# A change to a kernel

A Trainium2 kernel in raw Bass. Each change is traced through the code before it is run; then its result is given, and at the end why.

## The inputs

From the reference program:

~~~python
D_MODEL = 2048
BATCH = 1
SEQ = 128
DEPTH = 2
DEC_BATCH = 1
DEC_SEQ = 128
PAST_LEN = 128
GRID_W = 64
N_MIXERS = 2
N_HEADS = 16
HEAD_DIM = D_MODEL // N_HEADS
NA_ROWS_MAX = 8
NA_COLS = 16
RPB_R = 2 * NA_ROWS_MAX - 1
RPB_C = 2 * NA_COLS - 1
S5_CH = 16
S5_GROUPS = D_MODEL // S5_CH
S5_P = 64
Q_BLOCK = 128
EPS = 1e-6
DT_MIN = 0.001
DT_MAX = 0.1
kernel_name = "hybrid_na_s5_prefix_denoise_step"
_drawn_inputs = setup_inputs
def setup_inputs(seed: int = 0) -> dict:
    key = jax.random.key(seed)
    ks = jax.random.split(key, 32)
    f32 = jnp.float32
    d = D_MODEL
    sd = d ** -0.5
    def nrm(k, shape, s=1.0):
        return jax.random.normal(k, shape, f32) * s
    n_idx = jnp.arange(S5_P, dtype=f32)
    return {
        "x_prompt": nrm(ks[0], (BATCH, SEQ, d)),
        "x_sample": nrm(ks[1], (DEC_BATCH, DEC_SEQ, d)),
        "cache_l0_k": nrm(ks[2], (DEC_BATCH, PAST_LEN, N_HEADS, HEAD_DIM)),
        "cache_l0_v": nrm(ks[3], (DEC_BATCH, PAST_LEN, N_HEADS, HEAD_DIM)),
        "state_l1_s5": nrm(ks[4], (DEC_BATCH, 2, 2, S5_GROUPS, S5_P), 0.5),
        "c": nrm(ks[5], (DEC_BATCH, d)),
        "c_ctx": nrm(ks[6], (d,)),
        "l0_norm_g": 1.0 + nrm(ks[7], (d,), 0.1),
        "l0_w_ada": nrm(ks[8], (d, 3 * d), 0.5 * sd),
        "l0_b_ada": nrm(ks[9], (3 * d,), 0.01),
        "l0_w_in": nrm(ks[10], (d, 4 * d), sd),
        "l0_rpb": nrm(ks[11], (N_HEADS, RPB_R, RPB_C), 0.1),
        "l0_w_out": nrm(ks[12], (d, d), sd),
        "l1_norm_g": 1.0 + nrm(ks[13], (d,), 0.1),
        "l1_w_ada": nrm(ks[14], (d, 3 * d), 0.5 * sd),
        "l1_b_ada": nrm(ks[15], (3 * d,), 0.01),
        "l1_w_in": nrm(ks[16], (d, 2 * d), sd),
        "l1_a_re": -0.5 + nrm(ks[17], (2, S5_GROUPS, S5_P), 0.01),
        "l1_a_im": jnp.pi * n_idx + nrm(ks[18], (2, S5_GROUPS, S5_P), 0.01),
        "l1_log_dt": jax.random.uniform(ks[19], (2, S5_GROUPS), f32,
                                        minval=math.log(DT_MIN), maxval=math.log(DT_MAX)),
        "l1_b_re": nrm(ks[20], (2, S5_GROUPS, S5_P, S5_CH), (2.0 * S5_CH) ** -0.5),
        "l1_b_im": nrm(ks[21], (2, S5_GROUPS, S5_P, S5_CH), (2.0 * S5_CH) ** -0.5),
        "l1_c_re": nrm(ks[22], (2, S5_GROUPS, S5_CH, S5_P), (2.0 * S5_P) ** -0.5),
        "l1_c_im": nrm(ks[23], (2, S5_GROUPS, S5_CH, S5_P), (2.0 * S5_P) ** -0.5),
        "l1_d": nrm(ks[24], (d,)),
        "l1_w_glu": nrm(ks[25], (d, d), sd),
        "l1_b_glu": nrm(ks[26], (d,), 0.01),
        "l1_w_out": nrm(ks[27], (d, d), sd),
        "final_norm_g": 1.0 + nrm(ks[28], (d,), 0.1),
    }
def setup_inputs(seed=0):
    import zlib
    import numpy as np
    out = dict(_drawn_inputs(seed))
    spreads = {}
    factors = {'cache_l0_k': 2.937,
     'l0_b_ada': 4.257,
     'l0_rpb': 64.0,
     'l1_b_ada': 3.047,
     'l1_a_re': 20.615,
     'l1_b_glu': 64.0,
     'l1_c_re': 3.219,
     'l1_c_im': 3.234}
    for name, (base, spread) in spreads.items():
        noise = np.random.default_rng([zlib.crc32(name.encode()), seed]).standard_normal(out[name].shape)
        drawn = base * np.exp(spread * noise) if base else spread * noise
        out[name] = __import__('jax').numpy.asarray(drawn.astype(out[name].dtype))
    for name, factor in factors.items():
        out[name] = (out[name] * factor).astype(out[name].dtype)
    return out
~~~

## The kernel

This version passes the check below. Parts that the changes do not touch are left out, as marked.

~~~python
import math
from contextlib import ExitStack
import concourse.bass as bass
from concourse import mybir
import numpy as np
F32 = mybir.dt.float32
F32R = mybir.dt.float32r
ALU = mybir.AluOpType
ACT = mybir.ActivationFunctionType
AX = mybir.AxisListType.X
P = 128
D = 2048
KT = D // P
NS = 2
BN = 512
CK = 4
NCK = KT // CK
# ... lines 18 to 22 left out
NEG = -1e30
S5G, S5P, S5C = 128, 64, 16
CH = 4
NCH = P // CH
# ... lines 27 to 33 left out
B_IN0, B_OUT0, B_IN1, B_GLU, B_OUT1, B_END = 0, 16, 20, 28, 32, 36
A_EARLY = 8
UB = 2 * NCK
NU = B_END * UB
AHEAD = 3
# ... lines 39 to 46 stand in the diff
ROUND = 1.5 * 2.0 ** 23
# ... lines 48 to 55 stand in the diff
B_PAIR = B_GLU
ORDER_AT = tuple(UB * (B_IN1 + 1 + w) + 4 for w in range(NW))
# ... lines 58 to 81 left out
Y_AT = tuple(x + (4 if w < 2 else 3) for w, x in enumerate(HY_AT))
X_AT = {226: 3, 230: 4, 231: 5, 234: 6, 235: 7}
# ... lines 84 to 93 stand in the diff
    return next(((w, k - x) for w, x in enumerate(starts) if 0 <= k - x < n), None)
def quarters_at(starts, k):
# ... lines 96 to 104 stand in the diff
    return a % 12 >= 8
def fins(b):
    return sum(1 + is_gate(ada_beside(x)) for x in range(b) if ada_beside(x) is not None)
def fin_bank(b):
    return 4 if b == B_IN1 else 7
def ada_order(b):
    return sum(ada_beside(x) is not None for x in range(b))
def build(nc, d):
    with ExitStack() as ctx:
# ... lines 114 to 118 left out
        raw = at("raw", [P, 4, CK * BN], 0)
        whi = at("whi", [P, 4, 2, BN], 32 * K, F32R)
        wlo = at("wlo", [P, 4, 2, 2, BN], 0, F32R)
        araw = at("araw", [P, 2, CK * BN], 64 * K)
        xhi = at("xhi", [P, KT, NS, P], 80 * K, F32R)
        xlo = at("xlo", [P, KT, NS, P], 96 * K, F32R)
        X = at("X", [P, NS, D], 112 * K)
        gate = at("gate", [P, NS, D], 128 * K)
        WA = at("WA", [P, NS, D], 144 * K)
# ... lines 128 to 140 left out
        adasb = at("adasb", [P, 2, BN], m + 10 * K)
# ... lines 142 to 148 left out
        bias_b = at("bias_b", [P, BN], ar + 14 * K)
        kc_b = at("kc_b", [P, BN], ar + 16 * K)
        vc_b = at("vc_b", [P, BN], ar + 18 * K)
# ... lines 152 to 185 left out
        ps = ctx.enter_context(nc.psum_tensor("ps", [P, 8, BN], F32))
        band_d = nc.dram_tensor("band_scratch", (NW, 4, 4, 2, S5C, NDL * S5C), F32).ap()
        bt_d = nc.dram_tensor("btab_scratch", (NW, P, NR * 2 * P), F32).ap()
        ct_d = nc.dram_tensor("ctab_scratch", (NW, P, 4, 2 * CH * GQ * S5C), F32).ap()
        u_d = nc.dram_tensor("u_scratch", (NS * P, D), F32).ap()
# ... lines 191 to 193 left out
        s_const, s_pole, s_x = sem("const_in"), sem("poles_in"), sem("x_in")
        s_parb, s_parc = sem("b_params_in"), sem("c_params_in")
        s_raw = [sem(f"raw_in{i}") for i in range(4)]
        s_araw = [sem(f"araw_in{i}") for i in range(2)]
        s_hi, s_lo, s_wused = sem("w_hi"), sem("w_lo"), sem("w_used")
        s_ada0, s_ada1 = sem("ada_early_used"), sem("ada_used")
        s_cz, s_cond, s_adasb = sem("cond_zero"), sem("cond_ready"), sem("ada_sb")
        s_adaE, s_adaEout = sem("ada_early_fin"), sem("ada_early_out")
        s_adafin, s_adaout, s_bg = sem("ada_fin"), sem("ada_out"), sem("bgate_in")
        s_evA, s_evV = sem("acc_evacuated_act"), sem("acc_evacuated_dve")
        s_tp, s_taff, s_xhi, s_xlo = sem("t_pe"), sem("t_affine"), sem("x_hi"), sem("x_lo")
# ... lines 205 to 207 left out
        s_btm, s_btT, s_bs = sem("b_table"), sem("b_tr"), sem("b_staged")
# ... lines 209 to 211 left out
        s_band, s_bandsb, s_bandd, s_bandout = sem("band_pe"), sem("band_sb"), sem("band_d"), sem("band_stored")
        s_attin, s_kvout = sem("att_in"), sem("kv_out")
        s_qT, s_qTsb, s_kT, s_kTsb = sem("qT_pe"), sem("qT_sb"), sem("kT_pe"), sem("kT_sb")
        s_sc, s_sub, s_prob = sem("scores"), sem("scores_shifted"), sem("probs")
        s_pT, s_pTsb, s_pv, s_og = sem("pT_pe"), sem("pT_sb"), sem("pv"), sem("gated_o")
        s_x2in, s_stat, s_rstd, s_xn = sem("x_again"), sem("square_sums"), sem("rstd"), sem("x_normed")
# ... lines 218 to 234 left out
        def wait_evacuated(eng, b):
            if b < B_OUT0:
                eng.wait_ge(s_evA, NS * (b + 1))
            elif b < B_IN1:
                eng.wait_ge(s_evV, NS * (b - B_OUT0 + 1))
            elif b < B_GLU:
# ... lines 241 to 246 stand in the diff
                n[0] += 1
# ... lines 248 to 251 left out
        def _(sp):
# ... lines 253 to 262 stand in the diff
                        sp.wait_ge(s_bsout[half], 16 * NQ)
                    sp.wait_ge(s_ctout, 16 * NQ)
                    sp.wait_ge(s_bandout, 128 * NW)
                if n >= 4:
# ... lines 267 to 287 stand in the diff
                            sp.wait_ge(s_ada1, n - 1)
                        sp.dma_start(araw[:, n % 2], d["wada"][ada_beside(b), :, c]).then_inc(s_araw[n % 2], 16)
            for c in range(NCK):
                sp.wait_ge(s_fin, c + 1)
                cols = slice(c * BN, (c + 1) * BN)
                sp.dma_start(d["y"][:, :, cols].rearrange("s p c -> p s c"), X[:, :, cols]).then_inc(s_out, 16)
            sp.wait_ge(s_out, 64)
        @block.gpsimd
        def _(pool):
# ... lines 297 to 345 left out
            def store_bands(w):
                pool.wait_ge(s_bandd, 4 * (w + 1))
                for j in range(4):
                    for e in range(2):
                        p0 = 32 * j + 16 * e
                        pool.dma_start(band_d[w, :, j, e].rearrange("q c k -> c q k"),
# ... lines 352 to 384 stand in the diff
                pool.dma_start(X[:, st], d["x"][st]).then_inc(s_x2in, 16)
            quarter(12)
            for i in range(1, 4):
                quarter(12 + i)
                pool.wait_ge(s_adaout, 16 + 2 * i)
                gate_bias(4 + i)
            store_bands(NW - 1)
            for half in range(2):
                pool.wait_ge(s_bsout[half], 16 * NQ)
# ... lines 394 to 476 left out
        def _(pe):
            mm = nc.tensor.matmul
            tr = nc.tensor.transpose
            def ada_chunk(bank, rhs, c):
                for j in range(CK):
                    last = mm(ps[32 * j:32 * j + 32, bank], cT32[:, c * CK + j], rhs[:, j * BN:(j + 1) * BN],
                              start=c == 0, stop=c == NCK - 1)
                return last
            def ada_columns(a, out):
                for i in range(4):
                    last = mm(out[:, 2 * i:2 * i + 2], adasb[:, a % 2, i * P:(i + 1) * P], sel2[:],
                              start=True, stop=True)
# ... lines 489 to 501 stand in the diff
                    for half in range(2):
# ... lines 503 to 512 stand in the diff
                                if n >= 1:
                                    pe.wait_ge(s_bandd, n)
                            for r in range(2):
                                for ri in range(2):
                                    c0 = (2 * r + ri) * P
                                    src = bt[:, ri, 4 * half + 2 * r:4 * half + 2 * r + 2].rearrange("p e c -> p (e c)")
                                    last = tr(ps[:, 5 + half, c0:c0 + P], src, ident[:])
                            last.then_inc(s_btT, 1)
                    if k == units[3]:
# ... lines 522 to 527 stand in the diff
                            for ri in range(2):
                                for j in range(4):
                                    lhs = (bbf, bbb)[half][:, ri, 2 * j:2 * j + 2].rearrange("p e c -> p (e c)")
                                    j0 = (0, 2)[half]
                                    rhs = ce[:, ri, j0:j0 + CH].rearrange("p s (j e) c -> p e s j c", e=2)[:, :, :, j]
                                    out = ps[32 * j:32 * j + 32, 5, half * P:(half + 1) * P]
# ... lines 534 to 545 stand in the diff
                if i in (0, 2):
                    pe.wait_ge(s_xn, 4 * (i // 2) + g // 2 + 1)
                if i == 3:
# ... lines 549 to 559 stand in the diff
                if b in STAGES:
                    pe.wait_ge(s_xlo, TG * STAGES.index(b) + u + 1)
# ... lines 562 to 574 stand in the diff
                for st in range(NS):
                    for h in range(HB):
                        last = tr(ps[:, dst_bank + st, h * P:(h + 1) * P], src[:, st, h * P:(h + 1) * P], ident[:])
# ... lines 578 to 595 stand in the diff
                    pe.wait_ge(s_bs, 2 * (3 * hb + 3))
                    pe.wait_ge(s_attin, 48 * (hb + 1))
                    pe.wait_ge(s_adaout, fins(b))
# ... lines 599 to 622 left out
            def modulation(b, u):
                a0 = ada_beside(b - 1)
                a1 = ada_beside(b)
                if a0 is not None and u == 2:
                    pe.wait_ge(s_adasb, A_EARLY + ada_order(b))
                    if fins(b - 1) > 0:
                        pe.wait_ge(s_adaout, fins(b - 1))
                    if b % 4 == 3 and b < B_OUT0:
                        pe.wait_ge(s_sub, 3 * (b // 4 + 1))
                    elif 4 <= b < B_OUT0:
                        pe.wait_ge(s_pTsb, 3 * (b // 4))
                    if is_gate(a0):
                        last = mm(ps[:, fin_bank(b)], selbc[:, 0], adasb[:, a0 % 2], start=True, stop=True)
                    else:
                        last = ada_columns(a0, ps[:, fin_bank(b)])
                    last.then_inc(s_adafin, 1)
                if a0 is not None and u == 4 and is_gate(a0):
                    pe.wait_ge(s_adaout, fins(b - 1) + 1)
                    mm(ps[:, fin_bank(b)], selbc[:, 1], adasb[:, a0 % 2], start=True, stop=True).then_inc(s_adafin, 1)
                if a1 is not None and u % 4 == 3:
                    for c in (u // 2 - 1, u // 2):
# ... lines 644 to 650 stand in the diff
                if w == 0:
                    pe.wait_ge(s_adaout, fins(B_END))
# ... lines 653 to 699 left out
            def s5_beside(k):
# ... lines 701 to 706 left out
                if k == Y_AT[NW - 1] + 4:
                    pe.wait_ge(s_scan, NW)
                    pe.wait_ge(s_ysb, 4 * NW)
# ... lines 710 to 715 stand in the diff
                    pe.wait_ge(s_og, 8)
                if u == 0 and b == B_IN1:
                    pe.wait_ge(s_bandd, NQ)
                    pe.wait_ge(s_bs, 2 * NQ)
                if u == 0 and b == B_GLU:
# ... lines 721 to 727 stand in the diff
                    transposed(stage(k), g)
                unit(k, b, u)
# ... lines 730 to 735 stand in the diff
        def _(act):
            af = nc.scalar.activation
            act.wait_ge(s_const, 16 * 6)
            act.wait_ge(s_cz, 1)
            af(cT32[:, :, 0:NS], condT[:], ACT.Silu).then_inc(s_cond, 1)
            def square_sums(src, c, junk, before):
                for st in range(NS):
                    if before + st > 0:
                        act.wait_ge(s_stat, before + st)
                    af(junk(st), src[:, st, c * BN:(c + 1) * BN], ACT.Square,
                       accum_out=stat[:, 24 + NS * c + st:25 + NS * c + st]).then_inc(s_stat, 1)
            def junk_bank(st):
# ... lines 748 to 750 left out
            def scale_rows(i, src, dst):
                act.wait_ge(s_rstd, 2 * i + 1)
                af(stat[:, 8 * i + 4:8 * i + 6], stat[:, 8 * i + 2:8 * i + 4], ACT.Sqrt).then_inc(s_stat, 1)
                act.wait_ge(s_rstd, 2 * i + 2)
                for c in range(NCK):
                    cols = slice(c * BN, (c + 1) * BN)
                    for st in range(NS):
                        last = af(dst[:, st, cols], src[:, st, cols], ACT.Copy, scale=stat[:, 8 * i + 6 + st:8 * i + 7 + st])
                    last.then_inc(s_xn, 1)
            act.wait_ge(s_pole, 16 * 3)
            af(tmp[:, 3], tmp[:, 0], ACT.Exp).then_inc(s_exp, 1)
            act.wait_ge(s_ang, 1)
# ... lines 763 to 771 stand in the diff
                    for half in range(2):
                        if k == units[1] + half:
                            if n >= 1:
                                act.wait_ge(s_bsout[half], 16 * n)
                            act.wait_ge(s_btT, 2 * n + half + 1)
                            af(bs[:, half].rearrange("p x c -> p (x c)"), ps[:, 5 + half], ACT.Copy).then_inc(s_bs, 1)
                            c0 = (n % 4 * 2 + half) * BN
                            act.wait_ge(s_bs, 2 * n + half + 1)
                            act.dma_start(bt_d[n // 4, :, c0:c0 + BN], bs[:, half].rearrange("p x c -> p (x c)")).then_inc(s_bsout[half], 16)
                    if k == units[3]:
# ... lines 782 to 784 left out
                        bank = ps[:, 5]
# ... lines 786 to 806 stand in the diff
                act.wait_ge(s_tp, n + 1)
                done = TG // 2 * (i // 2) + g // 2 + 1
# ... lines 809 to 827 stand in the diff
                    if j == 0:
                        act.wait_ge(s_qT, hb)
                    elif j == 1:
# ... lines 831 to 836 left out
                        act.wait_ge(s_og, 2 * hb)
# ... lines 838 to 851 stand in the diff
                if (j, u) == (3, 1):
                    for i in range(3):
                        act.wait_ge(s_sub, 3 * hb + i + 1)
                        af(pr[:, i], pr[:, i], ACT.Exp).then_inc(s_prob, 1)
# ... lines 856 to 861 left out
            def s5_ordered(w):
# ... lines 863 to 865 left out
                for e in range(2):
                    dst = u2p[:].rearrange("p v (e t c) -> p v e t c", e=2, t=CH)[:, :, e]
                    af(dst, u2[:, :, e].rearrange("p t (v c) -> p v t c", c=S5C), ACT.Copy).then_inc(s_u2p, 1)
            def s5_transposed(w, i):
                act.wait_ge(s_uT, 2 * w + i + 1)
                dst = utf[:, w].rearrange("p (g v) m -> p v g m", g=2)[:, 4 * i:4 * i + 4]
# ... lines 872 to 902 left out
            def s5_outputs(w, q):
# ... lines 904 to 908 left out
                dst = ys[:, :, 64 * q:64 * q + 64].rearrange("p t (r c) -> p t r c", r=4)
# ... lines 910 to 917 left out
            def s5_beside(k):
# ... lines 919 to 929 left out
                if k == Y_AT[NW - 1] + 4:
# ... lines 931 to 959 stand in the diff
                        if w >= 2:
                            act.wait_ge(s_ubout[w % 2], 32 * (w // 2))
                        for st in range(NS):
                            af(ub[w % 2][:, st], ps[:, 2 * (b % 2) + st], ACT.Copy).then_inc(s_evA, 1)
# ... lines 964 to 974 left out
                    if b == B_IN1 - 1:
                        act.wait_ge(s_stat, 17)
                        scale_rows(1, X, WA)
                    if B_GLU <= b < B_OUT1:
                        for st in range(NS):
                            n = NS * (b - B_GLU) + st
                            act.wait_ge(s_evV, NS * (B_IN1 - B_OUT0) + n + 1)
# ... lines 982 to 988 stand in the diff
            scale_rows(2, X, WA)
        @block.vector
        def _(dve):
# ... lines 992 to 1106 left out
            def shift_or_scale(src, lay, a0, kt0, nk, done):
                nb = (nk + 3) // 4
                for isc in range(2):
                    a = a0 + 4 * isc
                    if src[isc] is None:
                        continue
                    val = src[isc]
                    bias = bT[:, a:a + nb].rearrange("p a i -> p (a i)").unsqueeze(2).to_broadcast([P, nk, NS])
                    if isc == 0:
                        last = tt(shT[:, lay, kt0:kt0 + nk], val, bias, ALU.add)
                    else:
                        t = modt[:, 0:nk * NS].rearrange("p (k s) -> p k s", s=NS)
                        seq(tt(t, val, bias, ALU.add))
# ... lines 1120 to 1134 stand in the diff
                lay = i // 2
                dve.wait_ge(s_tp, n + 1)
# ... lines 1137 to 1149 stand in the diff
            def over_keys(x):
                return x.unsqueeze(2).to_broadcast([P, HB, P])
# ... lines 1152 to 1180 left out
            def modulation(b, u):
                a0 = ada_beside(b - 1)
                if a0 is None or not (u == 3 or u == 5 and is_gate(a0)):
                    return
                part = (u - 3) // 2
                dve.wait_ge(s_adafin, fins(b - 1) + part + 1)
                i = a0 % 4
                if is_gate(a0):
                    dve.wait_ge(s_bg, 16 * (4 * (a0 // 12) + i + 1))
                    if a0 >= 12:
                        wait_evacuated(dve, b - 1)
                    tt(gate[:, part, i * BN:(i + 1) * BN], ps[:, fin_bank(b)], bgate[:], ALU.add).then_inc(s_adaout, 1)
                else:
                    val = ps[:, fin_bank(b), 0:4 * NS].rearrange("p (k s) -> p k s", s=NS)
                    scale = a0 % 12 >= 4
                    shift_or_scale((None, val) if scale else (val, None), a0 // 12, a0 - 4 * scale, 4 * i, 4, s_adaout)
# ... lines 1197 to 1229 left out
            def s5_beside(k):
                for due in SCAN.get(k, ()):
                    scan(*due)
# ... lines 1233 to 1249 stand in the diff
                    if w == 0:
                        wait_evacuated(dve, B_GLU - 1)
                    dve.wait_ge(s_yin[w], 16)
# ... lines 1253 to 1261 stand in the diff
                            dve.wait_ge(s_x2in, 32)
                        residual(b, 0, pr)
                    if b == B_IN1 - 1:
                        mean_squares(1)
                    if B_GLU <= b < B_OUT1:
                        c0 = (b - B_GLU) * BN
                        dve.wait_ge(s_wused, k + 1)
# ... lines 1269 to 1277 left out
                        for st in range(NS):
                            n = NS * (b - B_GLU) + st
                            dve.wait_ge(s_gsig, n + 1)
                            g_ = WA[:, st, c0:c0 + BN]
                            tt(g_, g_, tg[:, 2 + st], ALU.mult).then_inc(s_g, 1)
                    if b == B_OUT1:
# ... lines 1284 to 1290 stand in the diff
                                modulated(i, g)
                        for g in range(AHEAD):
                            low(i, g)
            mean_squares(2)
            for c in range(NCK):
                cols = slice(c * BN, (c + 1) * BN)
# ... lines 1297 to 1342 left out
    bias = np.where(ok[None], i["l0_rpb"][:, dr, dc], f(NEG))
# ... lines 1344 to 1350 left out
    st = i["state_l1_s5"][0].reshape(2, 2, NW, 2, NR, S5P)
# ... lines 1352 to 1369 left out
~~~

## The check

Each version is built for the chip and then run in the instruction-level simulator with its race detector on. The run must end, and the outputs must be finite and agree with the reference within bounds. A version can fail by a data race, a semaphore race, a deadlock, NaN or inf, wrong values, a read of memory that it has not written, or a refusal by the build. The simulator fills memory that was never written with NaN and refuses most reads of bytes that still belong to an earlier tile.

## Change 1, to the kernel above

~~~diff
--- before.py
+++ after.py
@@ -39,8 +39,10 @@
 TG = KT // 2
 STAGES = (B_IN0, B_OUT0, B_IN1, B_GLU, B_OUT1)
 def table_units(n):
+    if n < 3:
+        return ((4, 6, 8, 10, 11), (12, 14, 14, 19, 20), (17, 21, 21, 27, 28))[n]
     if n < 12:
-        steps = ((1, 3, 4, 7, 8), (11, 14, 15, 17, 18), (18, 21, 22, 27, 28))[n % 3] if n else (4, 6, 7, 9, 10)
+        steps = ((1, 3, 4, 7, 8), (11, 14, 15, 17, 18), (18, 21, 22, 27, 28))[n % 3]
         return tuple(UB * 4 * (n // 3) + u for u in steps)
     steps = ((2, 5, 6, 8, 9), (9, 11, 12, 14, 15), (16, 18, 19, 21, 22), (23, 25, 26, 28, 29))[n - 12]
     return tuple(UB * B_OUT0 + u for u in steps)
@@ -48,8 +50,8 @@
 TWO_PI_HI = 6.28125
 TWO_PI_LO = 2 * math.pi - TWO_PI_HI
 def ada_beside(b):
-    if 0 <= b < 12:
-        return 8 + b
+    if 2 <= b < 14:
+        return 8 + b - 2
     if B_OUT0 <= b < B_OUT0 + 4:
         return 20 + b - B_OUT0
     return None
@@ -84,10 +86,15 @@
 YZ_AT = (230, 231, 235, 236)
 BT_FROM = 84
 def place(k):
-    j = k - UB * B_PAIR
-    if 0 <= j < 2 * UB:
-        return B_PAIR + j // 2 % 2, 2 * (j // 4) + j % 2
+    for first in (B_IN0, B_PAIR):
+        j = k - UB * first
+        if 0 <= j < 2 * UB:
+            return first + j // 2 % 2, 2 * (j // 4) + j % 2
     return k // UB, k % UB
+def w_slot(g):
+    if g < 8:
+        return g % 2, g // 2 + 1
+    return ((g + 2) % 4, 8 + (g - 8) // 4 + 1) if g % 4 < 2 else ((g + 2) % 4, 4 + (g - 10) // 4 + 1)
 def c_slot(n):
     return (n % 2, n // 2 + 1) if n < 8 else (n % 4, n // 4 + (3 if n % 4 < 2 else -1))
 def s5_at(starts, n, k):
@@ -96,9 +103,15 @@
     return [(w, q) for w, x in enumerate(starts) for q in range(4) if x + (q // 2 if w == NW - 1 else q) == k]
 def ahead(k):
     b, u = k // UB, k % UB
+    if k < 2 * UB:
+        return ()
     if b in (B_PAIR, B_PAIR + 1):
         return (X_AT[k],) if k in X_AT else ()
     return (u + AHEAD,) if b in STAGES and u + AHEAD < TG else ()
+def q_at(hb):
+    return (1, 3) if hb else (2, 1)
+def k_at(hb):
+    return (2, 3) if hb else (2, 2)
 def stage(k):
     return max(i for i, b in enumerate(STAGES) if UB * b <= k)
 def is_gate(a):
@@ -241,6 +254,11 @@
                 eng.wait_ge(s_evA, NS * (B_OUT0 + b - B_IN1 + 1))
             else:
                 eng.wait_ge(s_evV, NS * (B_IN1 - B_OUT0 + b - B_GLU + 1))
+        def x_bank(n):
+            return 5 + (n % 2 if n < TG else n % 3)
+        def early_slot(e):
+            i = e % 4
+            return (raw[:, 2 + i], s_raw[2 + i]) if i < 2 else (araw[:, i - 2], s_araw[i - 2])
         def chain(eng, s):
             n = [0]
             def mark(ins):
@@ -253,10 +271,6 @@
             for name, dst in (("condT", condT), ("ident", ident), ("selbc", selbc),
                               ("sel2", sel2), ("bT", bT), ("gT", gT)):
                 sp.dma_start(dst[:], d[name]).then_inc(s_const, 16)
-            for e in range(A_EARLY * NCK):
-                if e >= 4:
-                    sp.wait_ge(s_ada0, e - 3)
-                sp.dma_start(raw[:, e % 4], d["wada"][e // NCK, :, e % NCK]).then_inc(s_raw[e % 4], 16)
             def b_table_quarter(n):
                 if n == 0:
                     for half in range(2):
@@ -267,21 +281,32 @@
                     sp.wait_ge(s_S, n - 3)
                 sp.dma_start(btab[:, n % 4].rearrange("p r i c -> p (r i c)"),
                              bt_d[n // 4, :, n % 4 * 4 * 2 * P:(n % 4 + 1) * 4 * 2 * P]).then_inc(s_bt[n % 4], 16)
-            for c in range(2):
-                sp.dma_start(araw[:, c], d["wada"][ada_beside(0), :, c]).then_inc(s_araw[c], 16)
             for g in range(B_END * NCK):
                 b, u = place(2 * g)
                 c = u // 2
                 for n in range(NQ):
                     if g == (BT_FROM if n < 4 else (S_AT[n // 4 - 1] + n % 4 + 8) // 2):
                         b_table_quarter(n)
-                if g < 4:
-                    sp.wait_ge(s_ada0, A_EARLY * NCK - 3 + g)
-                else:
+                if g < 8 and g % 2 == 0:
+                    for e in range(8 * c, 8 * c + 8):
+                        if e >= 4:
+                            sp.wait_ge(s_ada0, e - 3)
+                        dst, landed = early_slot(e)
+                        sp.dma_start(dst, d["wada"][c + 4 * (e // 4 % 2), :, e % 4]).then_inc(landed, 16)
+                if 2 <= g < 8:
+                    sp.wait_ge(s_wused, 2 * (g - 1))
+                elif 8 <= g < 10:
+                    sp.wait_ge(s_ada0, A_EARLY * NCK - 3 + g - 8)
+                elif g >= 10:
                     sp.wait_ge(s_wused, 2 * (g - 3))
-                sp.dma_start(raw[:, g % 4], d["w"][b, :, c]).then_inc(s_raw[g % 4], 16)
+                slot = w_slot(g)[0]
+                sp.dma_start(raw[:, slot], d["w"][b, :, c]).then_inc(s_raw[slot], 16)
+                if g == 2 * UB // 2 + 1:
+                    for c in range(2):
+                        sp.wait_ge(s_ada0, A_EARLY * NCK - 1 + c)
+                        sp.dma_start(araw[:, c], d["wada"][ada_beside(2), :, c]).then_inc(s_araw[c], 16)
                 b, half = (g // NCK - 1, 1) if g % NCK == 1 else (g // NCK, 0)
-                if g % 2 == 1 and (b, half) > (0, 0) and ada_beside(b) is not None:
+                if g % 2 == 1 and (b, half) > (2, 0) and ada_beside(b) is not None:
                     for c in (2 * half, 2 * half + 1):
                         n = NCK * ada_order(b) + c
                         if n >= 2:
@@ -352,33 +377,38 @@
                                        bands[p0:p0 + 16, :, e].rearrange("p q k c -> p q (k c)")).then_inc(s_bandout, 16)
             def gate_bias(i):
                 pool.dma_start(bgate[:], d["bgate"][i].partition_broadcast(P)).then_inc(s_bg, 16)
+            def attention_inputs(hb):
+                for name, dst in (("bias", bias_b), ("kcT", kc_b), ("vc", vc_b)):
+                    pool.dma_start(dst[:], d[name][hb]).then_inc(s_attin, 16)
             gate_bias(0)
             b_inputs(0)
             c_inputs(0)
             for hb in range(NH // HB):
                 if hb >= 1:
                     pool.wait_ge(s_pv, hb)
-                for name, dst in (("bias", bias_b), ("kcT", kc_b), ("vc", vc_b)):
-                    pool.dma_start(dst[:], d[name][hb]).then_inc(s_attin, 16)
-                if hb == 1:
-                    pool.wait_ge(s_adaout, 6)
-                    gate_bias(3)
+                    attention_inputs(hb)
                 if hb == 2:
                     pool.wait_ge(s_adaout, 8)
                     gate_bias(4)
                 quarter(3 * hb)
+                if hb == 0:
+                    pool.wait_ge(s_wused, 12)
+                    attention_inputs(hb)
+                if hb == 1:
+                    pool.wait_ge(s_adaout, 4)
+                    gate_bias(2)
                 quarter(3 * hb + 1)
+                if hb == 1:
+                    pool.wait_ge(s_adaout, 6)
+                    gate_bias(3)
                 pool.wait_ge(s_evA, NS * (4 * hb + 2))
                 pool.dma_start(d["new_k"][:, hb * BN:(hb + 1) * BN], qkvz[:, 1, 0]).then_inc(s_kvout, 16)
-                if hb == 0:
-                    pool.wait_ge(s_adaout, 2)
-                    gate_bias(1)
                 quarter(3 * hb + 2)
                 pool.wait_ge(s_evA, NS * (4 * hb + 3))
                 pool.dma_start(d["new_v"][:, hb * BN:(hb + 1) * BN], qkvz[:, 2, 0]).then_inc(s_kvout, 16)
                 if hb == 0:
-                    pool.wait_ge(s_adaout, 4)
-                    gate_bias(2)
+                    pool.wait_ge(s_adaout, 2)
+                    gate_bias(1)
             pool.wait_ge(s_og, 8)
             pool.wait_ge(s_kvout, 16 * 8)
             for st in range(NS):
@@ -489,13 +519,28 @@
                 return last
             pe.wait_ge(s_const, 16 * 6)
             pe.wait_ge(s_cond, 1)
-            def ada_early(a):
-                if a >= 2:
-                    pe.wait_ge(s_adasb, a - 1)
-                for c in range(NCK):
-                    pe.wait_ge(s_raw[c], 16 * (a + 1))
-                    last = ada_chunk(4 if a % 2 == 0 else 1, raw[:, c], c)
-                    last.then_inc(s_ada0, 1)
+            def ada_early(c, j):
+                for i in (j, j + 1):
+                    half, part = i // NCK, i % NCK
+                    if part == 0 and 2 * c + half > 0:
+                        pe.wait_ge(s_adasb, 2 * c + half)
+                    src, landed = early_slot(8 * c + i)
+                    pe.wait_ge(landed, 16 * (2 * c + half + 1))
+                    ada_chunk(4, src, part).then_inc(s_ada0, 1)
+            def early_columns(c):
+                if c >= 1:
+                    pe.wait_ge(s_adaEout, c)
+                pe.wait_ge(s_adasb, 2 * c + 2)
+                for half in range(2):
+                    last = ada_columns(half, ps[:, 7, 16 * c + 8 * half:16 * c + 8 * half + 8])
+                last.then_inc(s_adaE, 1)
+            def early_tiles(c):
+                for g in (2 * c, 2 * c + 1):
+                    if c == 2:
+                        pe.wait_ge(s_bs, g - 3)
+                    if g == 6:
+                        pe.wait_ge(s_bandd, 1)
+                    transposed(0, g)
             def tables(k):
                 for n in range(NQ):
                     units = table_units(n)
@@ -503,10 +548,10 @@
                         if k == units[1] + half:
                             if half == 0:
                                 pe.wait_ge(s_btm, 2 * (n + 1))
-                                pe.wait_ge(s_xlo, TG * (1 + n // 12))
+                                pe.wait_ge(s_xlo, TG * (1 + n // 12) if n else TG // 2)
                                 if n >= 3:
                                     pe.wait_ge(s_og, 2 * min(n // 3, 4))
-                                if n < 12 and n % 3 == 1:
+                                if 3 <= n < 12 and n % 3 == 1:
                                     pe.wait_ge(s_qTsb, 2 * (n // 3 + 1))
                                 if n < 12 and n % 3 == 2:
                                     pe.wait_ge(s_kTsb, 2 * (n // 3 + 1))
@@ -522,6 +567,8 @@
                         pe.wait_ge(s_ctm, 2 * (n + 1))
                         pe.wait_ge(s_ends, n + 1)
                         pe.wait_ge(s_bs, 2 * n + 1)
+                        if n == 1:
+                            pe.wait_ge(s_kTsb, 2)
                         if n < 12 and n % 3 == 2:
                             pe.wait_ge(s_sub, 3 * (n // 3 + 1))
                         for half in range(2):
@@ -534,12 +581,6 @@
                                     last = mm(out.rearrange("p (e s c) -> p e s c", e=2, c=S5C), lhs, rhs,
                                               start=ri == 0, stop=ri == 1)
                         last.then_inc(s_band, 1)
-            for a in range(A_EARLY):
-                ada_early(a)
-                pe.wait_ge(s_adasb, a + 1)
-                last = ada_columns(a, ps[:, 0, 8 * a:8 * a + 8])
-            last.then_inc(s_adaE, 1)
-            pe.wait_ge(s_adaEout, 1)
             def transposed(i, g):
                 n = TG * i + g
                 src = (WA, WA, WA, Y, WA)[i]
@@ -549,11 +590,13 @@
                     pe.wait_ge(s_yin[g // 2], 16)
                 if i == 4:
                     pe.wait_ge(s_g, 2 * (g // 2 + 1))
-                if g >= AHEAD:
+                if i == 0 and g >= 2:
+                    pe.wait_ge(s_xlo, g - 1)
+                if i >= 1 and g >= AHEAD:
                     pe.wait_ge(s_xlo, n - AHEAD + 1)
                 for k in range(2):
                     for st in range(NS):
-                        last = tr(ps[:, 5 + n % 3, (2 * k + st) * P:(2 * k + st + 1) * P],
+                        last = tr(ps[:, x_bank(n), (2 * k + st) * P:(2 * k + st + 1) * P],
                                   src[:, st, (2 * g + k) * P:(2 * g + k + 1) * P], ident[:])
                 last.then_inc(s_tp, 1)
             def unit(k0, b, u):
@@ -562,13 +605,13 @@
                 if u == 0 and b >= 2:
                     wait_evacuated(pe, b - 2)
                 pe.wait_ge(s_lo, k0 + 1)
-                s = k0 % 4
+                s, slot = k0 % 4, w_slot(k0 // 2)[0]
                 for k in range(2):
                     kt = 2 * u + k
                     for st in range(NS):
                         acc = ps[:, 2 * (b % 2) + st]
                         mm(acc, xhi[:, kt, st], whi[:, s, k], start=kt == 0, stop=False)
-                        mm(acc, xhi[:, kt, st], wlo[:, k0 // 2 % 4, k0 % 2, k], start=False, stop=False)
+                        mm(acc, xhi[:, kt, st], wlo[:, slot, k0 % 2, k], start=False, stop=False)
                         last = mm(acc, xlo[:, kt, st], whi[:, s, k], start=False, stop=kt == KT - 1)
                 last.then_inc(s_wused, 1)
             def q_or_k(src, dst_bank, s):
@@ -578,18 +621,19 @@
                 last.then_inc(s, 1)
             def attention(hb, b, u):
                 j = b % 4
-                if (j, u) == (1, 3):
+                if (j, u) == q_at(hb):
                     wait_evacuated(pe, 4 * hb)
                     pe.wait_ge(s_bandd, 3 * hb + 1)
-                    pe.wait_ge(s_bs, 2 * (3 * hb + 1))
+                    pe.wait_ge(s_bs, 2 * (3 * hb + 1) if hb else 4)
                     if hb >= 1:
                         pe.wait_ge(s_og, 2 * hb)
                     q_or_k(qkvz[:, 0], 5, s_qT)
-                if (j, u) == (2, 3):
+                if (j, u) == k_at(hb):
                     wait_evacuated(pe, 4 * hb + 1)
                     pe.wait_ge(s_qTsb, 2 * (hb + 1))
-                    pe.wait_ge(s_bandd, 3 * hb + 2)
-                    pe.wait_ge(s_bs, 2 * (3 * hb + 2))
+                    if hb >= 1:
+                        pe.wait_ge(s_bandd, 3 * hb + 2)
+                        pe.wait_ge(s_bs, 2 * (3 * hb + 2))
                     q_or_k(qkvz[:, 1], 5, s_kT)
                 if (j, u) == (2, 7):
                     pe.wait_ge(s_kTsb, 2 * (hb + 1))
@@ -644,7 +688,7 @@
                         if c == 0:
                             pe.wait_ge(s_adasb, A_EARLY + ada_order(b))
                         n = NCK * ada_order(b) + c
-                        pe.wait_ge(s_araw[n % 2], 16 * (n // 2 + 1))
+                        pe.wait_ge(s_araw[n % 2], 16 * (A_EARLY + n // 2 + 1))
                         ada_chunk(4, araw[:, n % 2], c).then_inc(s_ada1, 1)
             def s5_transposed(w):
                 pe.wait_ge(s_u2p, 2 * (w + 1))
@@ -710,6 +754,10 @@
                     for ri in range(2):
                         last = tr(ps[:, 4, ri * P:(ri + 1) * P], fs[:, ri], ident[:])
                     last.then_inc(s_fsT, 1)
+            for j in range(0, 2 * NCK, 2):
+                ada_early(0, j)
+            early_tiles(0)
+            early_columns(0)
             for k in range(NU):
                 b, u = place(k)
                 if u == 0 and b == B_OUT0:
@@ -721,7 +769,7 @@
                     pe.wait_ge(s_uTsb, 2 * NW)
                     pe.wait_ge(s_Ssb, 4 * 4 * NW)
                     pe.wait_ge(s_ysb, 8)
-                if u == 0 and b in STAGES:
+                if u == 0 and b in STAGES[1:]:
                     for g in range(AHEAD):
                         transposed(STAGES.index(b), g)
                 for g in ahead(k):
@@ -730,6 +778,13 @@
                 if b < B_OUT0:
                     attention(b // 4, b, u)
                 tables(k)
+                if k < UB * 2 - 4:
+                    c = k // 4 + 1
+                    if k % 4 == 3:
+                        early_tiles(c)
+                    ada_early(c, k % 4 * 2)
+                    if k % 4 == 3:
+                        early_columns(c)
                 modulation(b, u)
                 s5_beside(k)
         @block.scalar
@@ -763,9 +818,11 @@
             af(tmp[:, 5], tmp[:, 4], ACT.Exp)
             af(tmp[:, 9], tmp[:, 8], ACT.Sin)
             af(tmp[:, 10], tmp[:, 8], ACT.Sin, scale=0.5).then_inc(s_mag, 1)
-            def adasb_early(a):
-                act.wait_ge(s_ada0, NCK * (a + 1))
-                af(adasb[:, a % 2], ps[:, 4 if a % 2 == 0 else 1], ACT.Copy).then_inc(s_adasb, 1)
+            def adasb_early(c, half):
+                act.wait_ge(s_ada0, NCK * (2 * c + half + 1))
+                if c >= 1:
+                    act.wait_ge(s_adaE, c)
+                af(adasb[:, half], ps[:, 4], ACT.Copy).then_inc(s_adasb, 1)
             def tables(k):
                 for n in range(NQ):
                     units = table_units(n)
@@ -786,21 +843,18 @@
                         af(bands[:, n % 4, :, CH - 1:NDL], bank[:, 0:P].rearrange("p (e k c) -> p e k c", e=2, c=S5C), ACT.Copy)
                         af(bands[:, n % 4, :, 0:CH - 1], bank[:, P:2 * P].rearrange("p (e k c) -> p e k c", e=2, c=S5C)[
                             :, :, 0:CH - 1], ACT.Copy).then_inc(s_bandsb, 1)
-            for a in range(A_EARLY):
-                adasb_early(a)
-                if a == 2:
-                    act.wait_ge(s_x, 32)
-                    for c in range(NCK):
-                        square_sums(WA, c, junk_bank, NS * c)
-                if a == 3:
-                    act.wait_ge(s_stat, 8)
-                    scale_rows(0, WA, WA)
+            act.wait_ge(s_x, 32)
+            for c in range(NCK):
+                square_sums(WA, c, junk_bank, NS * c)
+            act.wait_ge(s_stat, 8)
+            scale_rows(0, WA, WA)
             def split(k):
                 g = k // 2
-                act.wait_ge(s_raw[g % 4], 16 * (A_EARLY * NCK // 4 + g // 4 + 1))
+                slot, loads = w_slot(g)
+                act.wait_ge(s_raw[slot], 16 * loads)
                 if k >= 4:
                     act.wait_ge(s_wused, k - 3)
-                src = raw[:, g % 4, (k % 2) * 2 * BN:(k % 2 + 1) * 2 * BN]
+                src = raw[:, slot, (k % 2) * 2 * BN:(k % 2 + 1) * 2 * BN]
                 af(whi[:, k % 4].rearrange("p k c -> p (k c)"), src, ACT.Copy).then_inc(s_hi, 1)
             def high(i, g):
                 n = TG * i + g
@@ -809,19 +863,19 @@
                 if i in (0, 2) and g % 2 == 0:
                     act.wait_ge(s_taff, done)
                 elif i in (0, 2):
-                    if g == 1:
-                        act.wait_ge(s_adaEout, 1)
-                        if i == 2:
-                            act.wait_ge(s_adaout, fins(B_OUT0))
+                    if i == 0:
+                        act.wait_ge(s_adaEout, g // 2 + 1)
+                    if i == 2 and g == 1:
+                        act.wait_ge(s_adaout, fins(B_OUT0))
                     for k in range(2):
                         for st in range(NS):
                             kt = 2 * g + k
-                            x = ps[:, 5 + n % 3, (2 * k + st) * P:(2 * k + st + 1) * P]
+                            x = ps[:, x_bank(n), (2 * k + st) * P:(2 * k + st + 1) * P]
                             last = af(x, x, ACT.Identity, bias=shT[:, i // 2, kt, st:st + 1],
                                       scale=gsT[:, i // 2, kt, st:st + 1])
                     last.then_inc(s_tact, 1)
                     act.wait_ge(s_tact, done)
-                af(xhi[:, 2 * g:2 * g + 2].rearrange("p k s c -> p (k s c)"), ps[:, 5 + n % 3], ACT.Copy).then_inc(s_xhi, 1)
+                af(xhi[:, 2 * g:2 * g + 2].rearrange("p k s c -> p (k s c)"), ps[:, x_bank(n)], ACT.Copy).then_inc(s_xhi, 1)
             def evacuate_in0(b):
                 hb, j = b // 4, b % 4
                 if hb >= 1:
@@ -838,14 +892,14 @@
                 for st in range(NS):
                     af(qkvz[:, j, st], ps[:, 2 * (b % 2) + st], ACT.Silu if j == 3 else ACT.Copy).then_inc(s_evA, 1)
             def attention(hb, j, u):
-                if (j, u) == (1, 3):
+                if (j, u) == q_at(hb):
                     act.wait_ge(s_qT, hb + 1)
                     if hb >= 1:
                         act.wait_ge(s_sc, hb)
                         act.wait_ge(s_pv, hb)
                     for st in range(NS):
                         af(qT[:, st], ps[:, 5 + st], ACT.Copy, scale=QSCALE).then_inc(s_qTsb, 1)
-                if (j, u) == (2, 3):
+                if (j, u) == k_at(hb):
                     act.wait_ge(s_kT, hb + 1)
                     for st in range(NS):
                         af(kT[:, st], ps[:, 5 + st], ACT.Copy).then_inc(s_kTsb, 1)
@@ -931,29 +985,41 @@
                     act.wait_ge(s_fsT, 1)
                     act.wait_ge(s_y, 4 * NW)
                     af(fso[:].rearrange("p i c -> p (i c)"), ps[:, 4, 0:2 * P], ACT.Copy).then_inc(s_fso, 1)
-            for k in range(-4, NU):
-                if k + 4 < NU:
+            def tiles_and_splits(c):
+                for g in (2 * c, 2 * c + 1):
+                    high(0, g)
+                for k in range(4 * c, 4 * c + 4):
+                    split(k)
+            adasb_early(0, 0)
+            adasb_early(0, 1)
+            tiles_and_splits(0)
+            for k in range(NU):
+                if 12 <= k < NU - 4:
                     split(k + 4)
-                b, u = place(k) if k >= 0 else (-1, UB + k)
+                b, u = place(k)
                 for g in ahead(k):
                     high(stage(k), g)
-                if k >= 0 and u == 0 and ada_beside(b - 1) is not None:
+                if u == 0 and ada_beside(b - 1) is not None:
                     a = ada_beside(b - 1)
                     act.wait_ge(s_ada1, NCK * ada_order(b))
                     if ada_order(b) > 2:
                         act.wait_ge(s_adafin, fins(b - 1))
                     af(adasb[:, a % 2], ps[:, 4], ACT.Copy).then_inc(s_adasb, 1)
-                if 0 <= b < B_OUT0:
+                if b < B_OUT0:
                     attention(b // 4, b % 4, u)
                 tables(k)
                 s5_beside(k)
+                if k < 2 * UB - 4 and k % 2 == 1:
+                    adasb_early(k // 4 + 1, k // 2 % 2)
+                if k < 2 * UB - 4 and k % 4 == 3:
+                    tiles_and_splits(k // 4 + 1)
                 if k + 1 == UB * B_OUT1:
                     for g in range(AHEAD):
                         high(STAGES.index(b + 1), g)
                 if u == UB - 1:
-                    if 0 <= b < B_GLU and not B_OUT0 <= b < B_IN1:
+                    if b < B_GLU and not B_OUT0 <= b < B_IN1:
                         act.wait_ge(s_wused, k + 1)
-                    if 0 <= b < B_OUT0:
+                    if b < B_OUT0:
                         evacuate_in0(b)
                     if B_IN1 <= b < B_IN1 + NW:
                         w = b - B_IN1
@@ -982,7 +1048,7 @@
                             if n >= 2:
                                 act.wait_ge(s_g, n - 1)
                             af(tg[:, 2 + st], tg[:, st], ACT.Sigmoid).then_inc(s_gsig, 1)
-                    if k + 1 in (UB * B_IN0, UB * B_OUT0, UB * B_IN1, UB * B_GLU):
+                    if k + 1 in (UB * B_OUT0, UB * B_IN1, UB * B_GLU):
                         for g in range(AHEAD):
                             high(STAGES.index((k + 1) // UB), g)
             act.wait_ge(s_stat, 26)
@@ -1120,15 +1186,12 @@
                         gain = gT[:, lay, kt0:kt0 + nk].unsqueeze(2).to_broadcast([P, nk, NS])
                         last = nc.vector.scalar_tensor_tensor(gsT[:, lay, kt0:kt0 + nk], t, 1.0, gain, ALU.add, ALU.mult)
                 last.then_inc(done, 1)
-            dve.wait_ge(s_adaE, 1)
-            cols = [ps[:, 0, 32 * i:32 * i + 32].rearrange("p (k s) -> p k s", s=NS) for i in range(2)]
-            shift_or_scale(cols, 0, 0, 0, KT, s_adaEout)
-            dve.wait_ge(s_adaEout, 1)
             def split(k):
                 g = k // 2
+                slot = w_slot(g)[0]
                 dve.wait_ge(s_hi, k + 1)
-                src = raw[:, g % 4, (k % 2) * 2 * BN:(k % 2 + 1) * 2 * BN]
-                tt(wlo[:, g % 4, k % 2].rearrange("p k c -> p (k c)"), src,
+                src = raw[:, slot, (k % 2) * 2 * BN:(k % 2 + 1) * 2 * BN]
+                tt(wlo[:, slot, k % 2].rearrange("p k c -> p (k c)"), src,
                    whi[:, k % 4].rearrange("p k c -> p (k c)").bitcast(F32), ALU.subtract).then_inc(s_lo, 1)
             def modulated(i, g):
                 n = TG * i + g
@@ -1137,13 +1200,13 @@
                 for k in range(2):
                     for st in range(NS):
                         kt = 2 * g + k
-                        x = ps[:, 5 + n % 3, (2 * k + st) * P:(2 * k + st + 1) * P]
+                        x = ps[:, x_bank(n), (2 * k + st) * P:(2 * k + st + 1) * P]
                         last = ts(x, x, gsT[:, lay, kt, st:st + 1], shT[:, lay, kt, st:st + 1], ALU.mult, ALU.add)
                 last.then_inc(s_taff, 1)
             def low(i, g):
                 n = TG * i + g
                 dve.wait_ge(s_xhi, n + 1)
-                tt(xlo[:, 2 * g:2 * g + 2].rearrange("p k s c -> p (k s c)"), ps[:, 5 + n % 3],
+                tt(xlo[:, 2 * g:2 * g + 2].rearrange("p k s c -> p (k s c)"), ps[:, x_bank(n)],
                    xhi[:, 2 * g:2 * g + 2].rearrange("p k s c -> p (k s c)").bitcast(F32), ALU.subtract).then_inc(s_xlo, 1)
             def by_head(x):
                 return x.rearrange("p (h c) -> p h c", h=HB)
@@ -1233,17 +1296,27 @@
                     for w, step in due:
                         if step == NCH - 1:
                             scanned(w)
-            for k in range(-4, NU):
-                if k + 4 < NU:
+            def tiles_and_splits(c):
+                dve.wait_ge(s_adaE, c + 1)
+                cols = [ps[:, 7, 16 * c + 8 * i:16 * c + 8 * i + 8].rearrange("p (k s) -> p k s", s=NS) for i in range(2)]
+                shift_or_scale(cols, 0, c, 4 * c, 4, s_adaEout)
+                dve.wait_ge(s_adaEout, c + 1)
+                modulated(0, 2 * c)
+                for g in (2 * c, 2 * c + 1):
+                    low(0, g)
+                for k in range(4 * c, 4 * c + 4):
+                    split(k)
+            tiles_and_splits(0)
+            for k in range(NU):
+                if 12 <= k < NU - 4:
                     split(k + 4)
-                b, u = place(k) if k >= 0 else (-1, UB + k)
+                b, u = place(k)
                 for g in ahead(k):
                     i = stage(k)
                     if i in (0, 2) and g % 2 == 0:
                         modulated(i, g)
                     low(i, g)
-                if k >= 0:
-                    modulation(b, u)
+                modulation(b, u)
                 s5_beside(k)
                 if k in YZ_AT:
                     w = YZ_AT.index(k)
@@ -1253,9 +1326,11 @@
                     cols = slice(w * BN, (w + 1) * BN)
                     tt(WA[:, :, cols], WA[:, :, cols], Y[:, :, cols], ALU.mult).then_inc(s_yz, 1)
                     dve.wait_ge(s_yz, w + 1)
-                if 0 <= b < B_OUT0:
+                if b < B_OUT0:
                     attention(b // 4, b % 4, u)
                 tables(k)
+                if k < 2 * UB - 4 and k % 4 == 3:
+                    tiles_and_splits(k // 4 + 1)
                 if u == UB - 1:
                     if B_OUT0 <= b < B_IN1:
                         if b == B_OUT0:
@@ -1284,7 +1359,7 @@
                         dve.wait_ge(s_back, 32)
                     if b >= B_OUT1:
                         residual(b, 1, tg)
-                    if k + 1 in (UB * B_IN0, UB * B_OUT0, UB * B_IN1, UB * B_GLU):
+                    if k + 1 in (UB * B_OUT0, UB * B_IN1, UB * B_GLU):
                         i = STAGES.index((k + 1) // UB)
                         if i in (0, 2):
                             for g in range(0, AHEAD, 2):
~~~

### Trace

1. Inventory, in diff order.
 - `table_units` moves quarters 0 to 2, and `ada_beside` moves gates 8..19 to b=2..13.
 - `place` interleaves blocks 0 and 1. `w_slot` gives weight slots and load counts.
 - `ahead` is empty for k<16. `q_at`/`k_at` move head group 0.
 - `x_bank` uses banks 5/6 for n<8, and `early_slot` uses raw[2], raw[3], araw[0], araw[1].
 - SP interleaves early ada loads with weights. Pool moves the gate biases and attention inputs.
 - PE gets `ada_early`, `early_columns` (bank 7) and `early_tiles`, with changed waits in tables, transposed, q and k.
 - ACT and DVE get `tiles_and_splits`, and their loops start at k=0.

2. Do the slots and counts match?
 - `w_slot(0..7)` gives slots 0,1 with loads 1..4.
 - g=8 gives (2,9), g=9 (3,9), g=10 (0,5), g=11 (1,5), g=12 (2,10), g=14 (0,6).
 - Each early slot receives 32/4 = 8 loads, so 9 is next in slots 2 and 3. For araw, `16 * (A_EARLY + n // 2 + 1)` begins at 144, which is load 9. The counts agree.

3. Can a raw slot be overwritten while still in use? wlo occupies the same 32 KiB as raw, so the last reader is a matmul.
 - g=2 waits s_wused 2, the end of units 0,1. g=7 waits 12, the end of g=5. g=10 waits 14, the end of g=6 in slot 0. g=12 waits 18, the end of g=8 in slot 2.
 - g=8 waits s_ada0 29, so e=28 in raw[2] has been read; g=9 waits 30. The araw reloads at g=9 wait 31 and 32, after e=30 and e=31. Closed.

4. Early loads: e=8c+i reads `wada[c + 4*(e//4%2)]`, part e%4. PE waits `16*(2c+half+1)`; for e=13 (c=1, half=1) that is 64, the fourth load of its slot. The row index a=c+4*half matches the DVE bias `a = a0 + 4*isc`, with `cols` at 16c and 16c+8 in bank 7. `nb`=1 and four kt give eight columns, so shapes fit.

5. Does SP lock against PE?
 - Before w g=2, e=12..15 need s_ada0 9..12, which PE gives at k=0,1. Units 0..3 need only g=0,1, already queued. g=3 needs s_wused 4.
 - `ada_early(2)` at k=4 needs e=16, queued after g=3.
 - At the end, e=31 needs s_ada0 28, given at k=9. g=7 needs s_wused 12, given at k=11, and units 12..15 use it later. No cycle.

6. Does ACT lock against PE in the prologue? PE part 0 of half 1 waits s_adasb 1, and ACT raises it after s_ada0 4. For c=1, ACT at k=1 waits s_ada0 12 (PE k=0,1) and s_adaE 1. PE at k=2 waits s_adasb 3, which that copy gives. At k=3 ACT does `adasb_early(1,1)` before the tiles. PE issues tiles, last ada parts, then columns. DVE waits s_adaE 2 before modulating. The chain runs forward, and c=3 at k=11 has the same shape.

7. Banks 5/6 in the first 16 units.
 - Quarter 0 transposes at k=6,7 after s_xlo 4; tiles 0..3 were made by k=3.
 - Tiles 4,5 at k=7 follow `tables(7)` and wait s_bs 1 and 2, so both table halves have been copied.
 - The band at k=10 overwrites bank 5 after unit 9 waited s_xlo 6, covering tile 4. Tile 6 waits s_bandd 1, and ACT and DVE call `tables(11)` before their c=3 work at k=11. Tile 7 waits s_xlo 6. Closed.

8. Units 14 to 28.
 - Quarter 1 writes banks 5/6 at 14,15 after s_xlo 8.
 - q at k=17 waits s_bs 4 and s_bandd 1.
 - k at k=18 waits s_qTsb 2.
 - Band 1 at k=19 waits s_kTsb 2.
 - Quarter 2 at 21 waits s_kTsb 2 and s_bandd 2.
 - q and k also wait s_evA 2 and 4, from evacuations at k=13 and k=15, where `place` gives u=7 for b=0 and b=1. Accumulators 0/1 and 2/3 stay apart. Closed.

9. Quarter 2 starts at unit 17, before quarter 1's band at 19,20. Could its table writes destroy `bbf` or `ce` under band 1? The DVE and Pool table lines are left out. Across engines those writes need a wait that covers band 1, and nothing printed shows it absent. PE at 17..19 needs splits DVE issued at k=13..15, so a DVE wait on band 1 would not lock. Open only in unseen lines.

10. Bank 4 and bank 7.
 - Each ada group waits the preceding copy (s_adasb 2c+half; 8 at b=2).
 - `early_columns(c)` waits s_adaEout c, so DVE is not reading bank 7. At b=3,u=2 bank 7 is rewritten with no adaout wait since fins(2)=0, but unit u=6 waited s_xlo 7, which DVE raises after s_adaEout 4. Closed.
 - adasb reuse at b=3 and b=4 is behind s_ada1 4 and 8; the Trainium skill's TensorE page says matmuls start and complete in program order, so early_columns(3) is past.
 - At b=14, the wait for fins(14)=16 is met at u=3.

11. Gate biases, with one `bgate` buffer. Bias 1 waits adaout 2 (k=29), needed at k=35. Bias 2 waits 4 (k=37), needed at 43. Bias 3 waits 6 (k=45) after quarter 4, whose last table step is k=50, needed at 51. Bias 4 waits 8. Each reuse follows both halves of the previous gate, and Pool's order shows no cycle.

12. ACT's adasb wait at b=5 is adafin fins(4)=4, covering a=8 and a=9. SP's later ada loads start at g=13 with `(2,1)`, n=2, wait s_ada1 1, reached at k=19, while g=13 itself waits s_wused 20. Chunks 2,3 are used at k=23. Closed.

13. Affines: DVE `modulated(0,2c)` raises s_taff to c+1, matching `done`=g//2+1. ACT waits s_adaEout c+1 for odd tiles before using shT/gsT. Stage 2 starts after four of each, as its formula expects.

14. The forecast is a pass. The riskiest new access is tiles 4..7 sharing banks 5/6 with table transposes, closed by `pe.wait_ge(s_bs, g - 3)` and `pe.wait_ge(s_bandd, 1)`. The remaining doubt is the overlap of quarters 1 and 2, which would be a race if real.

Verdict before the run: it passes the check (chance of passing: 73 in 100).

### Result

The version passed the check. It also gave the right result on a Trainium2 chip.

## Why change 1 passed

A near version deadlocked:

~~~text
DeadlockException: Deadlock detected!
simulate(): machine quiescent with 8 timeline(s) still parked — deadlock:
  Core 0: PE waits for ACT, ACT waits for PE.
  Core 0: PE is stuck at I-1676 (EventSemaphore, just before kernel.py:599): b_staged (Sem139) is 1 and must be >= 2. ACT I-7742 (Activation, kernel.py:834) would add 1, but comes 2 instructions after I-7739, where ACT is stuck; 30 more instructions would add to it.
  Core 0: ACT is stuck at I-7739 (EventSemaphore, just before kernel.py:825): ada_early_used (Sem114) is 22 and must be >= 24. PE I-1685 (Matmult, kernel.py:512) would add 1, but comes 8 instructions after I-1676, where PE is stuck; 9 more instructions would add to it.
[cut]
~~~

From that version to this one:

~~~diff
--- before.py
+++ after.py
@@ -1000,6 +1000,4 @@
                 for g in ahead(k):
                     high(stage(k), g)
-                if k < 2 * UB - 4 and k % 2 == 1:
-                    adasb_early(k // 4 + 1, k // 2 % 2)
                 if u == 0 and ada_beside(b - 1) is not None:
                     a = ada_beside(b - 1)
@@ -1012,4 +1010,6 @@
                 tables(k)
                 s5_beside(k)
+                if k < 2 * UB - 4 and k % 2 == 1:
+                    adasb_early(k // 4 + 1, k // 2 % 2)
                 if k < 2 * UB - 4 and k % 4 == 3:
                     tiles_and_splits(k // 4 + 1)
~~~

The easiest break is the order of ACT's work at k=7. `table_units(0)` is `(4, 6, 8, 10, 11)`, so quarter 0's half 1 is transposed by PE and copied by ACT at k=7. In the same step PE runs `tables(7)`, then `early_tiles(2)`, whose g=5 waits s_bs 2, and only then `ada_early(2, 6)`, which brings s_ada0 from 22 to 24. ACT must therefore issue the `bs` copy before `adasb_early(2, 1)`, which waits `NCK * (2 * c + half + 1)` = 24. This version does so: `tables(k)` stands above `adasb_early(k // 4 + 1, k // 2 % 2)`. The copy needs only s_btT 2, which PE has already given.

The near version had the `adasb_early` call above `tables(k)`. Its message gives both ends: PE at s_bs 1, needing 2, and ACT at s_ada0 22, needing 24. The 22 is 8 from the prologue plus 2 for each of k=0..6. Each engine's missing increment lay behind its own wait.

At k=11 tile 6 likewise waits s_bandd 1 before PE's last early ada parts. The printed ACT band copy stands below `if k == units[3]:`, which is k=10 for quarter 0, but lines between them are left out, so whether ACT's `tables(11)` matters there is not shown. What the old order would do there was not run.

The deciding rule, from the code and the message: an in-order engine must issue what its peer awaits before its own wait for an increment that lies behind the peer's wait.

The trace in hindsight. Steps 6 and 7 carried the forecast, but the case the near run broke, c=2 at k=7, was only half traced. Step 7 has PE's s_bs waits and places ACT's `tables(11)` before its c=3 work at k=11. No step places ACT's `tables(7)` before `adasb_early(2, 1)`.

Step 6 is false in "c=3 at k=11 has the same shape": c=1 has no table wait in `early_tiles`, while c=3 has `pe.wait_ge(s_bandd, 1)` at g=6, and c=2 waits s_bs 1 and 2.

Step 1 calls 8..19 gates, but `is_gate` holds there only for 8..11; 12..19 are shift and scale parts. Step 5 says units 12..15 use g=7, but units 12 and 13 use g=6 and only 14 and 15 use g=7. Neither slip changes the forecast. The other recounted slots, loads and semaphore values hold. Step 9 rested on left-out table lines; the pass shows no race there in the simulator, and the chip run gave the right result.

To carry over. When early work is interleaved into two in-order engine loops, check within each iteration, and for every chunk with its own extra wait, that each engine issues what the other awaits before its own wait for an increment that lies behind that other's wait.
